# A change to a kernel

A Trainium2 kernel in raw Bass. Each change is traced through the code before it is run; then its result is given, and at the end why.

## The inputs

From the reference program:

~~~python
D_MODEL = 2048
BATCH = 1
SEQ = 256
DEPTH = 1
CHUNK = 64
HEAD_DIM = 128
SWA_Q_HEADS = 8
SWA_KV_HEADS = 2
WINDOW = 128
WINDOW_CHUNKS = WINDOW // CHUNK
SB_HEADS = 8
SB_BLOCK = 128
DN_HEADS = 8
DN_CONV = 4
SWA_Q_W = SWA_Q_HEADS * HEAD_DIM
SWA_KV_W = SWA_KV_HEADS * HEAD_DIM
SB_W = SB_HEADS * HEAD_DIM
DN_W = DN_HEADS * HEAD_DIM
IN_WIDTHS = (SWA_Q_W, SWA_KV_W, SWA_KV_W,
             SB_W, SB_W, SB_W,
             3 * DN_W, DN_HEADS, DN_HEADS, DN_W,
             D_MODEL, D_MODEL, D_MODEL)
N_IN = sum(IN_WIDTHS)
N_GROUPS = 4
EXPERTS_PER_GROUP = 8
N_EXPERTS = N_GROUPS * EXPERTS_PER_GROUP
TOP_K = 2
D_EXPERT = 512
MOE_BLOCK = 128
PLE_DIM = 256
kernel_name = "hybrid_swa_stickbreak_gdn_hiermoe"
~~~

The reference program's inputs, by name, type and shape:

~~~text
x: float32 [1, 256, 2048]
p: float32 [1, 1, 256, 256]
mix_norm: float32 [1, 2048]
w_in: float32 [1, 2048, 14864]
swa_q_norm: float32 [1, 128]
swa_k_norm: float32 [1, 128]
swa_sinks: float32 [1, 8]
sb_q_norm: float32 [1, 128]
sb_k_norm: float32 [1, 128]
dn_conv: float32 [1, 4, 3072]
dn_a_log: float32 [1, 8]
dn_dt_bias: float32 [1, 8]
dn_out_norm: float32 [1, 128]
w_branch_a: float32 [1, 1024, 2048]
w_branch_b: float32 [1, 1024, 2048]
w_branch_c: float32 [1, 1024, 2048]
w_out: float32 [1, 2048, 2048]
ffn_norm: float32 [1, 2048]
w_group: float32 [1, 2048, 4]
b_group: float32 [1, 4]
w_router: float32 [1, 2048, 32]
b_router: float32 [1, 32]
w_e_gate: float32 [1, 32, 2048, 512]
w_e_up: float32 [1, 32, 2048, 512]
w_e_down: float32 [1, 32, 512, 2048]
ple_norm: float32 [1, 2048]
w_ple_gate: float32 [1, 2048, 2048]
w_ple_proj: float32 [1, 256, 2048]
~~~

## The kernel

This version passes the check below. Parts that the changes do not touch are left out, as marked.

~~~python
import concourse.bass as bass
from concourse import mybir
# ... lines 3 to 9 stand in the diff
ds = bass.ds
P = 128
D = 2048
KT = D // P
S = 256
TT = S // P
CH = 64
NCH = S // CH
NH = 8
SWQ, SWK, SWV = 0, 1024, 1280
SBQ, SBK, SBV = 1536, 2560, 3584
DNQ, DNK, DNV, DNAB, DNZ = 4608, 5632, 6656, 7680, 7696
GATE = 8720
N_IN = GATE + 3 * D
# ... lines 24 to 30 stand in the diff
BIG = 1e30
F_NGC, F_BETA, F_BEG, F_KD, F_SINK, F_CONV = 0, 2, 4, 6, 8, 9
NF = 21
SMALL, LATE = 11, 9
EXP_LN_SET = 6
PAIRS, PRO = 4, 4
# ... lines 37 to 41 left out
def out_units(n):
    return range(NG_U + 4 * n, NG_U + 4 * n + 4)
# ... lines 44 to 49 left out
def hybrid_trunk(nc, x, p, mix_norm, w_in, swa_q_norm, swa_k_norm, swa_sinks, sb_q_norm, sb_k_norm, dn_conv,
                 dn_a_log, dn_dt_bias, dn_out_norm, w_branch_a, w_branch_b, w_branch_c, w_out, ffn_norm, w_group,
                 b_group, w_router, b_router, w_e_gate, w_e_up, w_e_down, ple_norm, w_ple_gate, w_ple_proj, out):
    ctx = ExitStack()
    with ctx:
        def sb(name, shape, dt=F32):
# ... lines 56 to 65 stand in the diff
            base[f"ufull{b}"] = (f"full{b}", 16 * (1 + 2 * NH))
        base["u_hi"], base["u_lo"] = ("w_hi", PRO + 8 * NH), ("v_lo", 4 * NH + 2)
        for b in PL_PIECE:
            base[f"plfull{b}"] = (f"mfull{b}", 16 * (NE // 2 if b < 2 else NE))
        def sem(name):
            name = base.get(name, (name, 0))[0]
            if name not in sems:
                sems[name] = ctx.enter_context(nc.semaphore(name))
            return sems[name]
        def event(name, n):
            name, before = base.get(name, (name, 0))
            return sem(name), n + before
# ... lines 78 to 80 left out
        x_tok = sb("x_tok", [P, TT, D])
        xnT_at = -(-nc.sbuf_base // 32) * 32
        xnT = sb("xnT", [P, KT, S])
        mo_at = -(-nc.sbuf_base // 32) * 32
        mo = sb("mo", [P, 10240])
# ... lines 86 to 90 left out
        slot = [ring[:, 2048 * s:2048 * s + 2048].rearrange("p (t n) -> p t n", t=KT) for s in range(8)]
        arenas = [[ring, 16384, 24576], [mo, 0, 4096]]
        places = {}
# ... lines 94 to 107 left out
        pT = tmp(384)
# ... lines 109 to 115 left out
        abw, abT = r_dn.rearrange("p (t n) -> p t n", t=KT), r_sw
        v_sb = v_sb.rearrange("p (t n) -> p t n", t=TT)
        vt_sw = vt_sw.rearrange("p (g n) -> p g n", g=2)
        raw_sb = sb("raw_sb", [P, 2, S])
        raw_dn = sb("raw_dn", [P, 3, 3 + S])
        kT_sw = sb("kT_sw", [P, 2, S])
# ... lines 122 to 128 left out
        rb = sb("rb", [P, 64])
        gains = sb("gains", [P, 8])
        ng, ngf, ngp, ngr = (sb(n, [P, KT]) for n in ("ng", "ngf", "ngp", "ngr"))
        rs2 = sb("rs2", [P, 8])
# ... lines 133 to 135 left out
        ident, ones, nones, negL, upper = (sb(n, [P, P]) for n in ("ident", "ones", "nones", "negL", "upper"))
        scan_masks = sb("scan_masks", [P, 4 * P])
        capdn, nmask, cumc, sufc = (scan_masks[:, P * i:P * i + P] for i in range(4))
        pin = scan_masks[:].rearrange("p (j n) -> p j n", j=2)
        capsb, masksw = sb("capsb", [P, 3, P]), sb("masksw", [P, 3, P])
# ... lines 141 to 158 stand in the diff
        lT = raw_sb[0:NG + NE, 1, :]
        tail = mo[:, 8704:10240]
        selw = tail[:, 1408:1472].rearrange("p (t s) -> p t s", t=TT)
        xw = tail[:, 0:512].rearrange("p (t s) -> p t s", t=KT)
        sw = tail[:, 512:768].rearrange("p (t s) -> p t s", t=TT)
# ... lines 164 to 167 left out
        h_tok = hp[:, :].rearrange("p (t k c) -> p t k c", t=TT, k=KT)
# ... lines 169 to 182 left out
        uh, ul = ([w[:].rearrange("p t n -> p (t n)").rearrange("p (k n) -> p k n", k=4) for w in ws] for ws in (wh, wl))
        oh = nc.alloc_sbuf_tensor_at("oh", [P, 3, NH, S], F32R, offset=ring_at + 4 * 16384)
        ol = nc.alloc_sbuf_tensor_at("ol", [P, 3, NH, S], F32R, offset=mo_at + 4 * 4096)
        mh = nc.alloc_sbuf_tensor_at("mh", [P, KT, S], F32R, offset=mo_at)
        ml = nc.alloc_sbuf_tensor_at("ml", [P, KT, S], F32R, offset=hp_at)
# ... lines 188 to 200 left out
        bank = [ctx.enter_context(nc.psum_tensor(f"bank{i}", [P, 512], F32)) for i in range(8)]
# ... lines 202 to 222 left out
        def _(sp):
# ... lines 224 to 258 left out
            def unit_load(u):
# ... lines 260 to 266 left out
                else:
                    for i in range(12):
                        n, b = i // 3, i % 3
                        if u in gate_units(i):
                            k = 4 * (u - gate_units(i)[0])
                            of = w_in_v[:, k:k + 4, GATE + b * D + 512 * n:GATE + b * D + 512 * n + 512]
                        if u in branch_units(i):
                            k = 4 * (u - branch_units(i)[0])
                            of = w_br_v[b][:, k:k + 4, 512 * n:512 * n + 512]
# ... lines 276 to 311 left out
            def later_pieces(h, odd, skip_up=False):
                e = 2 * h + odd
                first = isinstance(h, int) and h == 0
                if not first:
                    before = blocks_before(e - 1)
                    for i in range(3):
                        if skip_up and i == 2:
                            continue
                        sp.wait_ge(*event(f"mused{i}", before))
                        expert_piece(i, e, odd).then_inc(sem(f"mfull{i + 6 * odd}"), 16)
                before = blocks_before(e)
                if first:
                    sp.wait_ge(*event("mused2", before))
                    expert_piece(2, e + 1).then_inc(sem("mfull2"), 16)
                for i in range(3, 6):
                    sp.wait_ge(*event(f"mused{i}" if i < 5 else "y_mm", before))
# ... lines 328 to 334 left out
            before = blocks_before(NE - 1)
            blocks = before + sp.value_load(jobs[0:1, 0, NE - 1:NE], min_val=0, max_val=7) + 1
            for u in range(NPL):
                if u < 4:
                    sp.wait_ge(*event(f"mused{PL_PIECE[u]}", before if u < 2 else blocks))
# ... lines 340 to 343 left out
            for n in range(4):
                for t in range(TT):
                    sp.wait_ge(*event("result", 2 * n + t + 1))
                    sp.dma_start(out_v[:, t, n * 512:n * 512 + 512], x_tok[:, t, n * 512:n * 512 + 512])\
                      .then_inc(sem("stored"), 16)
            sp.wait_ge(*event("stored", 16 * 8))
# ... lines 350 to 356 stand in the diff
            pool.memset(nones[:], -1.0)
            pool.memset(capsb[:], 0.0)
            pool.memset(capdn, 0.0)
            pool.memset(masksw[:], 0.0)
            pool.memset(row_cols, 0.0)
            pool.drain()
            pool.tensor_copy(iota[:], ioi).then_inc(sem("iota"), 1)
            sel_(out=ident[:], in_=ident[:], compare_op=ALU.not_equal, fill=1.0, base=0, pattern=[[-1, P]],
                 channel_multiplier=1).then_inc(sem("ident"), 1)
            sel_(out=negL[:], in_=nones[:], compare_op=ALU.is_ge, fill=0.0, base=0, pattern=[[-1, P]], channel_multiplier=1)
            sel_(out=upper[:], in_=ones[:], compare_op=ALU.is_gt, fill=0.0, base=0, pattern=[[1, P]], channel_multiplier=-1)
            for b in (0, 2):
                sel_(out=capsb[:, b, :], in_=capsb[:, b, :], compare_op=ALU.is_gt, fill=-BIG, base=0,
                     pattern=[[1, P]], channel_multiplier=-1)
# ... lines 371 to 375 left out
            pool.memset(masksw[CH:P, 1, CH:P], -BIG)
            pool.drain()
            pool.memset(masksw[0:CH, 0, CH:P], -BIG)
            pool.memset(masksw[0:CH, 2, CH:P], -BIG)
# ... lines 380 to 387 stand in the diff
                pool.tensor_tensor(xl[:, k:k + 4, 0:P], xnT[:, k:k + 4, 0:P], xh[:, k:k + 4, 0:P], ALU.subtract)\
                    .then_inc(sem("x_lo0"), 1)
# ... lines 390 to 396 left out
            def squares_lo(n):
                pool.wait_ge(*event("dn_sq", n))
                pool.tensor_tensor(dn_lo[:], sq_dn, dn_hi[:], ALU.subtract).then_inc(sem("dn_sq_lo"), 1)
            with pool.Fori(1, NH) as h:
                for s in range(1, 8, 2):
                    lo_pieces(s % PAIRS, 8 * h + s + PRO)
                    if s == 1:
# ... lines 404 to 410 stand in the diff
        @block.tensor
        def _(pe):
            mm = pe.matmul
            pe.wait_ge(*event("ident", 1))
            def transposes(src, ready, evac, base):
                for i in range(8):
# ... lines 417 to 419 left out
                    if i >= 4:
                        pe.wait_ge(*event(evac, base + i - 3))
# ... lines 422 to 425 left out
            def tile(to, p, t, lo, part=0, parts=1, hold=None):
                steps = [(w_, x_, k) for w_, x_ in ((wh[p], xh), (wh[p], xl), (wl[p], xh)) for k in range(KT)]
# ... lines 428 to 430 left out
                for i in range(part * n, part * n + n):
                    w_, x_, k = steps[i]
                    if i == 2 * KT:
                        pe.wait_ge(*event(*lo))
# ... lines 435 to 438 left out
            def key_pass(g, w_, x_, part, ready=()):
                for k in range(KT):
                    if k % 4 == 0:
                        for name, before in ready:
                            pe.wait_ge(*event(name, before + k // 4 + 1))
# ... lines 444 to 458 left out
            mm(bank[2][:], ones[:], sq_sb, start=True, stop=True).then_inc(sem("ksw_ss"), 1)
# ... lines 460 to 462 left out
            mm(bank[6][:, 0:60], ones[0:1, :], rows[0:1, 0:60], start=True, stop=True).then_inc(sem("rows_bc"), 1)
# ... lines 464 to 468 left out
            m.then_inc(sem("abT"), 1)
# ... lines 470 to 472 left out
            m.then_inc(sem("vT"), 1)
            PIECES = ((0, 6), (6, 12), (12, 20), (20, 32))
            def wide(h, q, hold=None):
                s = q // 4
                p, to = s % PAIRS, bank[s % 2]
# ... lines 478 to 494 left out
            def mix(m, n, dense):
# ... lines 496 to 553 left out
                for r in range(6):
# ... lines 555 to 576 left out
                    if r == 1:
# ... lines 578 to 580 left out
                        mm(bank[2][:, S + P:2 * S], v_sb[:, 1, :], am[:, S:3 * P], start=False, stop=True,
                           skip_group_check=True).then_inc(sem("sb_av"), 1)
# ... lines 583 to 618 left out
                mm(bank[5][:, 0:S], ones[:], sq_dn[:, 0:S], start=True, stop=True).then_inc(sem("dn_oss"), 1)
            pe.wait_ge(*event("kT_sw", 1))
            wide(0, 0)
            pe.wait_ge(*event("abT_sb", 1))
            pe.wait_ge(*event("rb", 1))
            for t in range(TT):
                m = mm(bank[6][:, 64 + 16 * t:80 + 16 * t], abT[:, t * P:t * P + P], ab_sel[:], start=True, stop=True)
            m.then_inc(sem("ab_tok"), 1)
# ... lines 627 to 630 left out
            mm(bank[7][:, 16:32], sufc, gt[:, 4, :], start=True, stop=True).then_inc(sem("gc"), 1)
# ... lines 632 to 647 left out
                    pe.wait_ge(*event("Gb", 4))
                    row_products(ex)
# ... lines 650 to 672 stand in the diff
                     lambda k, t: xl[:, k, tok(t)], 4 * j, j == 0, j == 3, a, b, hold)
            def first_gates(q, hold=None):
                if q == 0:
                    pe.wait_ge(*event("raw", 8 * NH))
                if q == FIRST:
                    pe.wait_ge(*event("sb_out", NH))
                i, q0, n = (0, 0, FIRST) if q < FIRST else (1, FIRST, 32 - FIRST)
                at, end = 96 * (q - q0) // n, 96 * (q - q0 + 1) // n
                while at < end:
                    b = min(end, at // 24 * 24 + 24)
                    gate_unit(i, at // 24, at % 24, b - at // 24 * 24, hold if b == end else None)
                    at = b
# ... lines 685 to 710 left out
            for i in range(12):
                if 1 <= i < 11:
                    gate(i + 1)
# ... lines 714 to 721 stand in the diff
                    for j in range(4):
                        m = pe.transpose(bank[4 + t][:, j * P:j * P + P], x_tok[:, t, (4 * n + j) * P:(4 * n + j) * P + P], ident[:])
                    m.then_inc(sem("x1T_in"), 1)
            def part_logits(n):
                pe.wait_ge(*event("x1T", 2 * n + 2))
# ... lines 727 to 731 left out
                if n == 2:
                    m.then_inc(sem("lT_mm"), 1)
                else:
                    m.then_inc(sem("lT_part"), 1)
            for n in range(4):
                pe.wait_ge(*event("gsig", 22 + 2 * n if n < 2 else 24))
                if n >= 2:
                    pe.wait_ge(*event("x1", 2 * n - 2))
# ... lines 740 to 782 stand in the diff
                pe.wait_ge(*event("x2", 2 * v - 1 + t))
# ... lines 784 to 798 stand in the diff
                    m = pe.transpose(bank[1][:, q * P:q * P + P], xg[:, q * P:q * P + P], ident[:])
                m.then_inc(sem("xw_mm"), 1)
                pe.wait_ge(*event("xw", v))
                for i, b in ((0, 0), (1, 0), (2, 1), (3, 1)):
                    piece, n = (at[i] + 6 * odd, gate_full) if i < 3 else (at[i], full)
                    pe.wait_ge(*event(f"mfull{piece}", n))
                    for k in range(8):
                        for j in range(4):
# ... lines 807 to 809 left out
                            if i == 2 and k == 0 and j == 0:
                                m.then_inc(sem(f"mused{at[1]}"), 1)
# ... lines 812 to 816 left out
                    else:
                        m.then_inc(sem(f"mused{at[i]}"), 1)
                pe.wait_ge(*event("sw", v))
                for t in range(TT):
                    m = pe.transpose(bank[2][:, t * P:t * P + P], sw[:, t, :], ident[:])
                    if t == 0:
                        m.then_inc(sem(f"mused{at[3]}"), 1)
                m.then_inc(sem("swT_mm"), 1)
                pe.wait_ge(*event("swT", v))
                pe.wait_ge(*event("hidden", v + 1))
                pe.transpose(bank[2][:, S:S + P], hh, ident[:]).then_inc(sem("hT_mm"), 1)
                pe.wait_ge(*event("hidT", v))
                for i in range(2):
                    pe.wait_ge(*event(f"mfull{4 + i}", full))
# ... lines 831 to 834 left out
                                   m_down[i][:, 0, a, j * 512:j * 512 + 512], start=(c == 0), stop=(c == 3))
                    if i == 1:
# ... lines 837 to 842 stand in the diff
                first = isinstance(h, int) and e == 0
                w0 = 0 if first else pe.value_load(jobs[0:1, 1, ds(e, 1)], min_val=0, max_val=64)
                more = pe.value_load(jobs[0:1, 0, ds(e, 1)], min_val=0, max_val=7)
                with pe.Fori(0, more + 1) as w:
                    window(w0 + w + 1, gate_full, full, odd, first)
            def ple_part(n):
                for t in range(TT):
                    for j in range(2):
# ... lines 851 to 860 stand in the diff
            with pe.Fori(2, 6) as h:
                for odd in range(2):
                    expert(h, odd)
                ple_part(h - 2)
            with pe.Fori(6, NE // 2) as h:
# ... lines 866 to 872 stand in the diff
                    pe.wait_ge(*event("x3_lo", i - 5))
                mm(bank[CHUNK_BANK[i]][:], swT[32 * j:32 * j + 32, t, :], ysb[32 * j:32 * j + 32, :], start=True, stop=True)\
# ... lines 875 to 882 left out
            def ple_mm(u, t, product, ks=range(8), first=False, last=False):
                x_, w_ = ((x3h, plh[u % 2]), (x3l, plh[u % 2]), (x3h, pll[u % 4]))[product]
# ... lines 885 to 888 left out
            pe.wait_ge(*event("y", w0 + more + 2))
            pe.wait_ge(*event("x2", 2 * (w0 + more) + 3))
# ... lines 891 to 896 left out
            for q in range(4):
                u, ks = q // 2, range(4 * (q % 2), 4 * (q % 2) + 4)
# ... lines 899 to 930 left out
        def bc(ap, shape):
            return ap.to_broadcast(shape)
        @block.scalar
        def _(act):
            def f(out, in_, func, **kw):
                return act.activation(out, in_, func, **kw)
# ... lines 937 to 1125 left out
            def o_hi(b):
                f(oh[:, b, :, :], outs[:, b, :, :], ACT.Copy).then_inc(sem("o_hi"), 1)
            mix(NH, lambda s: o_hi(s - 4) if s in (4, 5) else None, unit_hi, lambda: sig(0))
            unit_hi(10)
            act.wait_ge(*event("head", NH + 1))
# ... lines 1131 to 1142 left out
            act.wait_ge(*event("lT_mm", 1))
            f(lT, bank[6][0:NG + NE, 0:S], ACT.Copy).then_inc(sem("lT"), 1)
            x1_squares(3)
            for t in range(TT):
                f(sm[:, 8 + 4 * t:12 + 4 * t], sm[:, 4 * t:4 * t + 4], ACT.Copy, accum_out=rs2[:, t:t + 1])
# ... lines 1148 to 1155 stand in the diff
            for t in range(TT):
                f(lg[:, t, 0:NG], lg[:, t, 0:NG], ACT.Exp, bias=rsm[:, 6, t:t + 1], accum_out=rsm[:, 9, t:t + 1])
            act.drain().then_inc(sem("gexps"), 1)
            def window(v):
                act.wait_ge(*event("gate_mm", v))
                f(eg, bank[0][:, 0:P], ACT.Sigmoid).then_inc(sem("gate_sig"), 1)
                act.wait_ge(*event("swT_mm", v))
                f(swT, bank[2][:, 0:S].rearrange("p (t n) -> p t n", t=TT), ACT.Copy).then_inc(sem("swT"), 1)
                act.wait_ge(*event("hT_mm", v))
                f(hT, bank[2][:, S:S + P], ACT.Copy).then_inc(sem("hidT"), 1)
                act.wait_ge(*event("y_mm", v))
                f(ysb, bank[3][:], ACT.Copy).then_inc(sem("y"), 1)
            act.wait_ge(*event("jobs", 1))
            with act.Fori(0, NE) as e:
                more = act.value_load(jobs[0:1, 0, ds(e, 1)], min_val=0, max_val=7)
                w0 = act.value_load(jobs[0:1, 1, ds(e, 1)], min_val=0, max_val=64)
# ... lines 1172 to 1220 left out
        def _(dve):
            tt, ts, stt = dve.tensor_tensor, dve.tensor_scalar, dve.scalar_tensor_tensor
            def nxt():
                dve.drain()
            dve.memset(epsb[:], EPS).then_inc(sem("eps"), 1)
# ... lines 1226 to 1237 left out
            ts(x_n[:, 0, :], x_tok[:, 0, :], rs2[:, 4:5], None, ALU.mult).then_inc(sem("x_n0"), 1)
# ... lines 1239 to 1244 left out
                   bc(ng[:, k:k + 4].unsqueeze(2), [P, 4, P]), ALU.mult).then_inc(sem("xnT"), 1)
            dve.wait_ge(*event("full0", 16))
            dve.tensor_copy(wh[0][:], slot[0]).then_inc(sem("w_hi0"), 1)
# ... lines 1248 to 1262 left out
            dve.tensor_copy(rb[:, 0:60], bank[6][:, 0:60]).then_inc(sem("rb"), 1)
# ... lines 1264 to 1267 left out
                .then_inc(sem("kT_sw"), 1)
# ... lines 1269 to 1272 left out
            tt(g_(0), ab_psum[:, :, 0:8], bc(rb[:, 0:8].unsqueeze(1), [P, TT, 8]), ALU.add).then_inc(sem("ab_v"), 1)
# ... lines 1274 to 1280 left out
            dve.tensor_copy(gt[:, 6:8, :].rearrange("p i n -> p (i n)"), bank[7][:, 0:32]).then_inc(sem("gc_sb"), 1)
# ... lines 1282 to 1360 left out
                tt(spd, spd, bc(upper[:].unsqueeze(1), [P, 2, P]), ALU.mult).then_inc(sem("sb_sp"), 1)
# ... lines 1362 to 1453 left out
            def unit_lo(u):
                dve.wait_ge(*event("u_hi", u + 1))
                tt(ul[u % PAIRS], unit_slot[u % PAIRS], uh[u % PAIRS], ALU.subtract).then_inc(sem("u_lo"), 1)
            def o_lo(b):
                dve.wait_ge(*event("o_hi", b + 1))
                tt(ol[:, b, :, :], outs[:, b, :, :], oh[:, b, :, :], ALU.subtract).then_inc(sem("o_lo"), 1)
            mix(NH, lambda j: None, lambda: o_lo(0), lambda s: (unit_lo(s), o_lo(1) if s == 8 else None), lambda s: None)
            def prod(i):
                b = i % 3
                dve.wait_ge(*event("gsig", 2 * i + 2))
                dve.wait_ge(*event("unit_mm", branch_units(i)[1] + 1))
# ... lines 1465 to 1469 left out
                for t in range(TT):
                    if b:
                        tt(macc[t], macc[t], esig[t], ALU.add).then_inc(sem("merging"), 1)
                    else:
                        dve.engine_nop().then_inc(sem("merging"), 1)
            def merged_lo(n):
                for t in range(TT):
# ... lines 1477 to 1490 stand in the diff
                    if n == 3:
                        dve.wait_ge(*event("lT_part", 2))
                    tt(x1T[n % 2][:, :, t * P:t * P + P], bank[4 + t][:].rearrange("p (k n) -> p k n", k=4),
                       bc(ngr[:, 4 * n:4 * n + 4].unsqueeze(2), [P, 4, P]), ALU.mult).then_inc(sem("x1T"), 1)
            unit_lo(10)
            o_lo(2)
            for u in range(11, NU):
# ... lines 1498 to 1503 left out
                if u in (79, 83, 87):
                    x1_add((u - 79) // 4)
                if u in (81, 85):
# ... lines 1507 to 1574 stand in the diff
            tt(R(10), R(10), R(9), ALU.mult)
            nxt()
            dve.reciprocal(R(11), R(10))
# ... lines 1578 to 1597 stand in the diff
                for t in range(TT):
                    dve.tensor_copy(pple[:, t, ds(n * 512, 512)], bank[t][:])
            def add(v, t):
                dve.wait_ge(*event("c_mm", 2 * v - 1 + t))
                for j in range(4):
# ... lines 1603 to 1613 stand in the diff
                   bc(ngf[:].rearrange("p (j q) -> p q j", j=4).unsqueeze(3), [P, 4, 4, WIN]), ALU.mult)\
                    .then_inc(sem("xw"), 1)
                add(v, 0)
# ... lines 1617 to 1643 stand in the diff
                expert(2 * h)
                expert(2 * h + 1)
                projected(h - 2)
            with dve.Fori(12, NE) as e:
                expert(e)
            def chunk_add(i):
# ... lines 1650 to 1652 left out
                tt(o, o, bank[CHUNK_BANK[i]][:], ALU.add).then_inc(sem("x2_last"), 1)
            def chunk_lo(i):
                t, j = i // 4, i % 4
                hi = x3h[:, 4 * j:4 * j + 4, t * P:t * P + P]
                dve.wait_ge(*event("x3_hi", CHUNK_ORDER.index(i) + 1))
                tt(x3l[:, 4 * j:4 * j + 4, t * P:t * P + P], bank[CHUNK_BANK[i]][:].rearrange("p (k n) -> p k n", k=4), hi,
                   ALU.subtract).then_inc(sem("x3_lo"), 1)
# ... lines 1660 to 1706 left out
~~~

## The check

Each version is built for the chip and then run in the instruction-level simulator with its race detector on. The run must end, and the outputs must be finite and agree with the reference within bounds. A version can fail by a data race, a semaphore race, a deadlock, NaN or inf, wrong values, a read of memory that it has not written, or a refusal by the build. The simulator fills memory that was never written with NaN and refuses most reads of bytes that still belong to an earlier tile.

## Change 1, to the kernel above

~~~diff
--- before.py
+++ after.py
@@ -3,7 +3,7 @@
 from contextlib import ExitStack
 F32 = mybir.dt.float32
 F32R = mybir.dt.float32r
-I32 = mybir.dt.int32
+I32, U32 = mybir.dt.int32, mybir.dt.uint32
 ALU = mybir.AluOpType
 ACT = mybir.ActivationFunctionType
 AX = mybir.AxisListType
@@ -24,7 +24,6 @@
 NE, NG, EPG = 32, 4, 8
 DE = 512
 WIN = 32
-NSLOT = 2 * S
 PLE = 256
 HS = P ** -0.5
 EPS = 1e-6
@@ -56,10 +55,10 @@
             return ctx.enter_context(nc.sbuf_tensor(name, shape, dt))
         sems = {}
         base = {name: (group, i) for group, names in (
-            ("pool_step", ("ab_zero", "iota", "ident", "consts")),
-            ("pe_step", ("ksw_ss", "rows_bc", "abT", "vT", "ab_tok", "gc", "lT_mm", "logits", "pT_mm", "counts", "places", "slots")),
+            ("pool_step", ("ab_zero", "iota", "ident", "consts", "upto", "h_tok1")),
+            ("pe_step", ("ksw_ss", "rows_bc", "abT", "vT", "ab_tok", "gc", "lT_mm", "last_t0", "logits", "pT_mm", "places", "counts")),
             ("act_step", ("x_squares0", "x_rms0", "x_squares1", "x_rms", "x_n1", "ksw_sq", "ksw_rt", "v_raw", "abT_sb", "vt_sw", "ab_sp", "gc_exp", "x1_rms", "gexps")),
-            ("dve_step", ("eps", "x_bias0", "x_n0", "x_bias1", "w_hi0", "rb", "kT_sw", "ab_v", "g", "gc_sb", "maxes", "chosen", "pT", "windows",
+            ("dve_step", ("eps", "x_bias0", "x_n0", "x_bias1", "w_hi0", "rb", "kT_sw", "ab_v", "g", "gc_sb", "maxes", "chosen", "pT",
                           "jobs"))) for i, name in enumerate(names)}
         base.update(x3T_in=("xnT_in", 8), late_in=("x_in0", 16), x_in=("x_half0", 16), wpp_in=("x_half1", 16))
         for b in range(PAIRS):
@@ -141,18 +140,16 @@
         ones_r = sb("ones_r", [P, P], F32R)
         dn_hi, dn_lo = (nc.alloc_sbuf_tensor_at(name, [P, 512], F32R, offset=places[of])
                         for name, of in (("dn_hi", "r_dn"), ("dn_lo", "sq_dn")))
-        iota = sb("iota", [P, NSLOT + WIN])
-        ioi = xnT[:, :, :].rearrange("p t s -> p (t s)")[:, 0:NSLOT + WIN].bitcast(I32)
+        iota = sb("iota", [P, S + WIN + 1])
+        ioi = xnT[:, :, :].rearrange("p t s -> p (t s)")[:, 0:S + WIN + 1].bitcast(I32)
         wr = sb("wr", [P, KT, NG + NE])
         lg = sb("lg", [P, TT, NG + NE])
-        desc = sb("desc", [P, NG + NE])
-        rt = raw_dn[:, :, :].rearrange("p a b -> p (a b)")[:, 0:768].rearrange("p (i t e) -> p i t e", i=12, t=TT)
+        desc = sb("desc", [P, NG])
+        rt = [m[:].rearrange("p b n -> p (b n)")[:, 64 * i:64 * i + 64].rearrange("p (t e) -> p t e", t=TT)
+              for m in (capsb, masksw) for i in range(6)]
         rsm = sb("rsm", [P, 16, TT])
-        thr = sb("thr", [NE, 8])
-        cntb, nwb = raw_sb[0:NE, 0, 0:P], raw_sb[0:NE, 0, P:S]
-        cmp8 = sb("cmp8", [NE, 8])
         posw = sb("posw", [P, 4, NE])
-        jobs = sb("jobs", [1, 3, NE], I32)
+        jobs = sb("jobs", [1, 3, NE + 1], I32)
         pw = sb("pw", [P, 4])
         xg = mo[:, 8192:8704]
         x1T = [mo[:, 8192 + 1024 * i:9216 + 1024 * i].rearrange("p (k s) -> p k s", k=4) for i in range(2)]
@@ -350,7 +347,7 @@
         @block.gpsimd
         def _(pool):
             sel_ = pool.affine_select
-            pool.iota(ioi, pattern=[[1, NSLOT + WIN]], base=0, channel_multiplier=0)
+            pool.iota(ioi, pattern=[[1, S + WIN + 1]], base=0, channel_multiplier=0)
             pool.memset(r_dn, 0.0).then_inc(sem("ab_zero"), 1)
             pool.memset(ident[:], 0.0)
             pool.memset(ones[:], 1.0)
@@ -380,8 +377,6 @@
             pool.drain()
             pool.memset(masksw[:, 1, 0:CH], -BIG)
             pool.tensor_scalar(desc[:, 0:NG], iota[:, 0:NG], -1.0, float(NG), ALU.mult, ALU.add)
-            pool.tensor_scalar(desc[:, NG:NG + NE], iota[:, 0:NE], -1.0, float(NE), ALU.mult, ALU.add)
-            pool.tensor_scalar(thr[:], iota[0:NE, 0:8], float(WIN), float(WIN), ALU.mult, ALU.add)
             pool.drain().then_inc(sem("consts"), 1)
             for k in range(0, KT, 4):
                 pool.wait_ge(*event("x_hi", k // 4 + 1))
@@ -404,7 +399,12 @@
                         squares_lo(h)
             lo_pieces(1, 8 * NH + 1 + PRO)
             squares_lo(NH)
-            pool.wait_ge(*event("jobs", 1))
+            pool.wait_ge(*event("sb_sp", NH))
+            pool.tensor_tensor(upper[:], upper[:], ident[:], ALU.add).then_inc(sem("upto"), 1)
+            pool.wait_ge(*event("x1_rms", 1))
+            pool.tensor_scalar(h_tok[:, 1, 4:KT, :], x_tok[:, 1, :].rearrange("p (c k) -> p k c", k=KT)[:, 4:KT, :],
+                               rs2[:, 5:6], 1.0, ALU.mult, ALU.mult).then_inc(sem("h_tok1"), 1)
+            pool.wait_ge(*event("chosen", 1))
             pool.memset(swT, 0.0)
             pool.memset(ysb, 0.0)
             pool.drain().then_inc(sem("y"), 1)
@@ -650,23 +650,26 @@
             pe.wait_ge(*event("ones_r", 1))
             with pe.Fori(1, NH) as h:
                 mix(h - 1, h, lambda q, hold=None: wide(h, q, hold))
-            def unit(u, to, hi, lo, k0, first, last, a=0, b=24, hold=None):
+            BY_PRODUCT = [(i, t, k) for i in range(3) for t in range(TT) for k in range(4)]
+            BY_TOKENS = [(i, t, k) for t in range(TT) for i in range(3) for k in range(4)]
+            def unit(u, to, hi, lo, k0, first, last, a=0, b=24, hold=None, steps=BY_PRODUCT):
                 p = u % PAIRS
-                steps = [(x_, w_, t, k) for x_, w_ in ((hi, uh), (lo, uh), (hi, ul)) for t in range(TT) for k in range(4)]
                 if a == 0:
                     pe.wait_ge(*event("u_hi", u + 1))
                 for j in range(a, b):
-                    x_, w_, t, k = steps[j]
-                    if j == 16 and u == 1:
+                    i, t, k = steps[j]
+                    x_, w_ = ((hi, uh), (lo, uh), (hi, ul))[i]
+                    if (i, t, k) == (2, 0, 0) and u == 1:
                         pe.wait_ge(*event("w_lo", 4 * NH + 2))
-                    elif j == 16:
+                    elif (i, t, k) == (2, 0, 0):
                         pe.wait_ge(*event("u_lo", u + 1 if u else 2))
                     if hold and j == b - 1:
                         hold()
-                    m = mm(to[t][:], x_(k0 + k, t), w_[p][:, k, :], start=(first and j < 8 and k == 0),
-                           stop=(last and j >= 16 and k == 3))
+                    m = mm(to[t][:], x_(k0 + k, t), w_[p][:, k, :], start=(first and i == 0 and k == 0),
+                           stop=(last and i == 2 and k == 3))
                 if b == 24:
                     m.then_inc(sem("unit_mm"), 1)
+                return m
             tok = lambda t: slice(t * P, t * P + P)
             def gate_unit(i, j, a=0, b=24, hold=None):
                 unit(gate_units(i)[j], bank[2 * (i % 2):2 * (i % 2) + 2], lambda k, t: xh[:, k, tok(t)],
@@ -714,8 +717,8 @@
                 if i in (3, 6, 9):
                     merged_transposes(i // 3 - 1)
                 branch(i)
-            def x1_transposes(n):
-                for t in range(TT):
+            def x1_transposes(n, tiles=range(TT)):
+                for t in tiles:
                     pe.wait_ge(*event("x1", 2 * n + t + 1))
                     if n:
                         pe.wait_ge(*event("x1T", 2 * n - 1 + t))
@@ -740,43 +743,51 @@
                 for j in range(4):
                     if n == 0:
                         pe.wait_ge(*event("mT_lo", 2 * j + 2))
-                    unit(out_units(n)[j], bank[2 * (n % 2):2 * (n % 2) + 2], lambda k, t: mh[:, k, tok(t)],
-                         lambda k, t: ml[:, k, tok(t)], 4 * j, j == 0, j == 3)
+                    of = (out_units(n)[j], bank[2 * (n % 2):2 * (n % 2) + 2], lambda k, t: mh[:, k, tok(t)],
+                          lambda k, t: ml[:, k, tok(t)], 4 * j, j == 0, j == 3)
+                    if n == 3 and j == 3:
+                        unit(*of, 0, 12, steps=BY_TOKENS).then_inc(sem("last_t0"), 1)
+                        unit(*of, 12, 18, steps=BY_TOKENS)
+                        x1_transposes(3, (0,))
+                        unit(*of, 18, 24, steps=BY_TOKENS)
+                    else:
+                        unit(*of)
                     if n == 0 and j == 0:
                         merged_transposes(3)
                     if n and j == 1:
                         x1_transposes(n - 1)
                     if n and j == 2:
                         part_logits(n - 1)
-            x1_transposes(3)
+            def first_logits(t):
+                mm(bank[7][:, t * 36:t * 36 + 36], lT[:, t * P:t * P + P], ident[0:NG + NE, 0:NG + NE], start=True, stop=False)
+            def last_logits(t, ks):
+                for k in ks:
+                    m = mm(bank[7][:, t * 36:t * 36 + 36], x1T[1][:, k, t * P:t * P + P], wr[:, 12 + k, :], start=False,
+                           stop=(k == 3))
+                return m
             pe.wait_ge(*event("lT", 1))
-            for t in range(TT):
-                pe.wait_ge(*event("x1T", 7 + t))
-                logits = bank[7][:, t * 36:t * 36 + 36]
-                mm(logits, lT[:, t * P:t * P + P], ident[0:NG + NE, 0:NG + NE], start=True, stop=False)
-                for k in range(4):
-                    m = mm(logits, x1T[1][:, k, t * P:t * P + P], wr[:, 12 + k, :], start=False, stop=(k == 3))
-            m.then_inc(sem("logits"), 1)
+            first_logits(0)
+            pe.wait_ge(*event("x1T", 7))
+            last_logits(0, range(2))
+            x1_transposes(3, (1,))
+            last_logits(0, range(2, 4))
+            first_logits(1)
+            pe.wait_ge(*event("x1T", 8))
+            last_logits(1, range(4)).then_inc(sem("logits"), 1)
             pe.wait_ge(*event("p_in", 32))
             for j in range(2):
                 for t in range(TT):
                     m = pe.transpose(bank[0][:, (2 * j + t) * P:(2 * j + t) * P + P], pin[:, t, j * P:j * P + P], ident[:])
             m.then_inc(sem("pT_mm"), 1)
             pe.wait_ge(*event("chosen", 1))
-            O = rt[:, 6]
-            mm(bank[6][0:NE, 128:256], O[:, 0, :], ones[:], start=True, stop=False)
-            mm(bank[6][0:NE, 128:256], O[:, 1, :], ones[:], start=False, stop=True).then_inc(sem("counts"), 1)
+            O = rt[6]
+            pe.wait_ge(*event("upto", 1))
             mm(bank[7][:, 0:32], upper[:], O[:, 0, :], start=True, stop=False, skip_group_check=True)
             mm(bank[7][:, 32:64], upper[:], O[:, 1, :], start=False, stop=False, skip_group_check=True)
-            mm(bank[7][:, 32:64], ones[:], O[:, 0, :], start=False, stop=False, skip_group_check=True)
-            pe.wait_ge(*event("windows", 1))
-            for t in range(TT):
-                m = mm(bank[7][:, t * 32:t * 32 + 32], cntb, upper[0:NE, 0:NE], start=False, stop=(t == 1),
-                       skip_group_check=True)
-            m.then_inc(sem("places"), 1)
-            mm(bank[2][:, 0:32], cntb, upper[0:NE, 0:NE], start=True, stop=True)
-            mm(bank[2][:, 32:64], nwb, upper[0:NE, 0:NE], start=True, stop=True)
-            mm(bank[2][:, 64:96], nwb, ident[0:NE, 0:NE], start=True, stop=True).then_inc(sem("slots"), 1)
+            mm(bank[7][:, 32:64], ones[:], O[:, 0, :], start=False, stop=True, skip_group_check=True)\
+                .then_inc(sem("places"), 1)
+            mm(bank[6][:, 128:160], ones[:], O[:, 0, :], start=True, stop=False)
+            mm(bank[6][:, 128:160], ones[:], O[:, 1, :], start=False, stop=True).then_inc(sem("counts"), 1)
             def combine(v, t):
                 if t == 0:
                     pe.wait_ge(*event("y", v))
@@ -784,15 +795,18 @@
                 for j in range(4):
                     m = mm(bank[4 + j][:], swT[32 * j:32 * j + 32, t, :], ysb[32 * j:32 * j + 32, :], start=True, stop=True)
                 return m
-            def window(v, gate_full, full, odd, first=False):
-                at = (2, 3, 0, 1) if first else (0, 1, 2, 3)
-                pe.wait_ge(*event("selw", v))
+            def gather(v, n):
+                pe.wait_ge(*event("selw", n))
                 pe.wait_ge(*event("hidden", v))
                 for t in range(TT):
                     for j in range(4):
                         m = mm(bank[0][32 * j:32 * j + 32, :], selw[:, t, :], h_rows[:, t, 512 * j:512 * j + 512],
                                start=(t == 0), stop=(t == 1))
                 m.then_inc(sem("xg_mm"), 1)
+            def window(v, gate_full, full, odd, first=False):
+                at = (2, 3, 0, 1) if first else (0, 1, 2, 3)
+                if not first:
+                    gather(v, v + 1)
                 combine(v, 0).then_inc(sem("c_mm"), 1)
                 pe.wait_ge(*event("xg", v))
                 for q in range(4):
@@ -837,6 +851,8 @@
                         m.then_inc(sem("y_mm"), 1)
                     else:
                         m.then_inc(sem("mused4"), 1)
+                if first:
+                    gather(v + 1, v + 1)
             def expert(h, odd):
                 e = 2 * h + odd
                 gate_full, full = (h + 1) * 16, (e + 1) * 16
@@ -851,10 +867,12 @@
                         m = mm(bank[t][:], kT_sw[:, j, t * P:t * P + P], wpp[:, j, ds(n * 512, 512)],
                                start=(j == 0), stop=(j == 1))
                 m.then_inc(sem("pple_mm"), 1)
+            pe.wait_ge(*event("h_tok", 2))
+            pe.wait_ge(*event("h_tok1", 1))
+            gather(1, 1)
             pe.wait_ge(*event("jobs", 1))
-            pe.wait_ge(*event("h_tok", 2))
+            expert(0, 0)
             pe.wait_ge(*event("wpp_in", 16))
-            expert(0, 0)
             expert(0, 1)
             expert(1, 0)
             expert(1, 1)
@@ -866,7 +884,7 @@
                 for odd in range(2):
                     expert(h, odd)
             more = pe.value_load(jobs[0:1, 0, NE - 1:NE], min_val=0, max_val=7)
-            w0 = pe.value_load(jobs[0:1, 1, NE - 1:NE], min_val=0, max_val=64)
+            w0 = pe.value_load(jobs[0:1, 1, NE - 1:NE], min_val=1, max_val=64)
             def last_rows(i):
                 t, j = i // 4, i % 4
                 if i >= 6:
@@ -1148,8 +1166,8 @@
             act.drain()
             inverse_root(rs2[:, 4:6], rs2[:, 0:2], 1.0 / D).then_inc(sem("x1_rms"), 1)
             act.drain()
-            for t in range(TT):
-                f(h_tok[:, t, :, :], x_tok[:, t, :].rearrange("p (c k) -> p k c", k=KT), ACT.Copy,
+            for t, k in ((0, KT), (1, 4)):
+                f(h_tok[:, t, 0:k, :], x_tok[:, t, :].rearrange("p (c k) -> p k c", k=KT)[:, 0:k, :], ACT.Copy,
                   scale=rs2[:, 4 + t:5 + t]).then_inc(sem("h_tok"), 1)
             act.wait_ge(*event("maxes", 1))
             f(rsm[:, 8, :], rsm[:, 7, :], ACT.Exp)
@@ -1477,14 +1495,17 @@
                     dve.wait_ge(*event("mT_hi", 2 * n + t + 1))
                     tt(ml[:, 4 * n:4 * n + 4, t * P:t * P + P], bank[6 + t][:].rearrange("p (k n) -> p k n", k=4),
                        mh[:, 4 * n:4 * n + 4, t * P:t * P + P], ALU.subtract).then_inc(sem("mT_lo"), 1)
-            def x1_add(n):
-                dve.wait_ge(*event("unit_mm", out_units(n)[3] + 1))
+            def x1_add(n, tiles=range(TT)):
+                if tiles == (0,):
+                    dve.wait_ge(*event("last_t0", 1))
+                else:
+                    dve.wait_ge(*event("unit_mm", out_units(n)[3] + 1))
                 dve.wait_ge(*event("x_in", 16))
-                for t in range(TT):
+                for t in tiles:
                     o = x_tok[:, t, n * 512:n * 512 + 512]
                     tt(o, o, bank[2 * (n % 2) + t][:], ALU.add).then_inc(sem("x1"), 1)
-            def x1_evac(n):
-                for t in range(TT):
+            def x1_evac(n, tiles=range(TT)):
+                for t in tiles:
                     dve.wait_ge(*event("x1T_in", 2 * n + t + 1))
                     if n == 2:
                         dve.wait_ge(*event("lT_part", 1))
@@ -1507,68 +1528,66 @@
                     x1_evac((u - 81) // 4)
                 unit_lo(u)
             x1_evac(2)
-            x1_add(3)
-            x1_evac(3)
+            for t in range(TT):
+                x1_add(3, (t,))
+                x1_evac(3, (t,))
+            dve.memset(jobs[0:1, 1, 0:1], 0)
             dve.wait_ge(*event("logits", 1))
             R = lambda i: rsm[:, i, :]
-            b8 = lambda i, w: bc(rsm[:, i, :].unsqueeze(2), [P, TT, w])
+            of_tile = lambda i, t: rsm[:, i, t:t + 1]
             dve.wait_ge(*event("x1_rms", 1))
             for t in range(TT):
                 stt(lg[:, t, :], bank[7][:, 36 * t:36 * t + 36], rs2[:, 4 + t:5 + t], rb[:, 24:60], ALU.mult, ALU.add)
             nxt()
-            g4 = rt[:, 0, :, 0:NG]
+            g4 = rt[0][:, :, 0:NG]
             dve.tensor_reduce(R(0), lg[:, :, 0:NG], AX.X, ALU.max)
             nxt()
-            tt(g4, lg[:, :, 0:NG], b8(0, NG), ALU.is_equal)
+            for t in range(TT):
+                stt(g4[:, t, :], lg[:, t, 0:NG], of_tile(0, t), desc[:], ALU.is_equal, ALU.mult)
             ts(R(6), R(0), -1.0, None, ALU.mult)
             nxt()
-            tt(g4, g4, bc(desc[:, 0:NG].unsqueeze(1), [P, TT, NG]), ALU.mult)
-            nxt()
             dve.tensor_reduce(R(1), g4, AX.X, ALU.max)
             nxt()
-            tt(g4, bc(desc[:, 0:NG].unsqueeze(1), [P, TT, NG]), b8(1, NG), ALU.is_equal)
-            nxt()
-            gm = rt[:, 1, :, 0:NG]
-            ts(gm, g4, 1.0, BIG, ALU.subtract, ALU.mult)
-            nxt()
-            el = rt[:, 2]
             for t in range(TT):
-                e4 = el[:, t, :].rearrange("p (g e) -> p g e", g=NG)
-                tt(e4, lg[:, t, NG:].rearrange("p (g e) -> p g e", g=NG), bc(g4[:, t, :].unsqueeze(2), [P, NG, EPG]), ALU.mult)
-            nxt()
+                ts(g4[:, t, :], desc[:], of_tile(1, t), 2 * BIG, ALU.is_equal, ALU.mult)
+            nxt()
+            el, oh1, oh2, O = rt[2], rt[3], rt[4], rt[6]
+            top, at = rt[5][:, :, 0:8], rt[9][:, :, 0:8].bitcast(U32)
             for t in range(TT):
-                e4 = el[:, t, :].rearrange("p (g e) -> p g e", g=NG)
-                tt(e4, e4, bc(gm[:, t, :].unsqueeze(2), [P, NG, EPG]), ALU.add)
-            nxt()
-            def first_max(m, first, one_hot, scratch):
-                dve.tensor_reduce(R(m), el, AX.X, ALU.max)
-                nxt()
-                tt(scratch, el, b8(m, NE), ALU.is_equal)
-                nxt()
-                tt(scratch, scratch, bc(desc[:, NG:].unsqueeze(1), [P, TT, NE]), ALU.mult)
-                nxt()
-                dve.tensor_reduce(R(first), scratch, AX.X, ALU.max)
-                nxt()
-                tt(one_hot, bc(desc[:, NG:].unsqueeze(1), [P, TT, NE]), b8(first, NE), ALU.is_equal)
-                nxt()
-            oh1, oh2 = rt[:, 3], rt[:, 4]
-            first_max(2, 3, oh1, rt[:, 5])
-            stt(el, oh1, -3e38, el, ALU.mult, ALU.add)
-            nxt()
-            first_max(4, 5, oh2, rt[:, 5])
-            tt(R(7), R(4), R(2), ALU.subtract).then_inc(sem("maxes"), 1)
-            O = rt[:, 6]
+                stt(el[:, t, :].rearrange("p (g e) -> p g e", g=NG), bc(g4[:, t, :].unsqueeze(2), [P, NG, EPG]), BIG,
+                    lg[:, t, NG:].rearrange("p (g e) -> p g e", g=NG), ALU.subtract, ALU.min)
+            nxt()
+            for t in range(TT):
+                dve.max(top[:, t, :], el[:, t, :])
+            nxt()
+            for t in range(TT):
+                dve.max_index(at[:, t, :], top[:, t, :], el[:, t, :])
+            tt(R(7), top[:, :, 1], top[:, :, 0], ALU.subtract).then_inc(sem("maxes"), 1)
+            nxt()
+            for j, one_hot in enumerate((oh1, oh2)):
+                tt(one_hot, bc(iota[:, 0:NE].unsqueeze(1), [P, TT, NE]), bc(at[:, :, j:j + 1], [P, TT, NE]), ALU.is_equal)
+            nxt()
             tt(O, oh1, oh2, ALU.add).then_inc(sem("chosen"), 1)
             dve.wait_ge(*event("pT_mm", 1))
             dve.tensor_copy(kT_sw[:].rearrange("p j s -> p (j s)"), bank[0][:]).then_inc(sem("pT"), 1)
+            dve.wait_ge(*event("places", 1))
+            tt(posw[:, 0:2, :], bank[7][:, 0:64].rearrange("p (t e) -> p t e", t=TT), O, ALU.mult).then_inc(sem("hidden"), 1)
+            nxt()
+            of_first = lambda i: posw[:, i, 0:1]
+            of_expert = lambda i: pw[:, i:i + 1]
+            def rows_of(c, of):
+                for t in range(TT):
+                    i = ts(selw[:, t, :], iota[:, ds(c + 1, WIN)], of(t), None, ALU.is_equal)
+                i.then_inc(sem("selw"), 1)
+            rows_of(0, of_first)
             dve.wait_ge(*event("counts", 1))
-            dve.tensor_copy(cntb, bank[6][0:NE, 128:256])
-            nxt()
-            tt(cmp8[:], bc(cntb[:, 0:1], [NE, 8]), thr[:], ALU.is_gt)
-            nxt()
-            dve.tensor_reduce(thr[:, 0:1], cmp8[:], AX.X, ALU.add)
-            nxt()
-            ts(nwb, bc(thr[:, 0:1], [NE, P]), 1.0, None, ALU.add).then_inc(sem("windows"), 1)
+            ts(jobs[0:1, 2, 0:NE], bank[6][0:1, 128:160], 1.0, 0.0, ALU.subtract, ALU.max)
+            nxt()
+            ts(jobs[0:1, 0, 0:NE], jobs[0:1, 2, 0:NE], 5, None, ALU.logical_shift_right)
+            nxt()
+            dve.tensor_tensor_scan(jobs[0:1, 1, 1:NE + 1], jobs[0:1, 0, 0:NE], ones[0:1, 0:NE], 0.0, ALU.add, ALU.add)\
+                .then_inc(sem("jobs"), 1)
+            dve.engine_nop().then_inc(sem("x2"), 1)
             dve.wait_ge(*event("gexps", 1))
             ts(R(10), R(8), 1.0, None, ALU.add)
             nxt()
@@ -1578,20 +1597,10 @@
             nxt()
             tt(R(12), R(11), R(8), ALU.mult)
             nxt()
-            tt(rt[:, 7], oh1, b8(11, NE), ALU.mult)
-            tt(rt[:, 8], oh2, b8(12, NE), ALU.mult)
-            nxt()
-            tt(posw[:, 2:4, :], rt[:, 7], rt[:, 8], ALU.add)
-            dve.wait_ge(*event("places", 1))
-            pos = bank[7][:, 0:64].rearrange("p (t e) -> p t e", t=TT)
-            stt(rt[:, 9], pos, 1.0, O, ALU.add, ALU.mult)
-            nxt()
-            ts(posw[:, 0:2, :], rt[:, 9], 1.0, None, ALU.subtract).then_inc(sem("hidden"), 1)
-            dve.wait_ge(*event("slots", 1))
-            dve.tensor_copy(jobs[0:1, 2, :], bank[2][0:1, 0:32])
-            dve.tensor_copy(jobs[0:1, 1, :], bank[2][0:1, 32:64])
-            ts(jobs[0:1, 0, :], bank[2][0:1, 64:96], 1.0, None, ALU.subtract).then_inc(sem("jobs"), 1)
-            dve.engine_nop().then_inc(sem("x2"), 1)
+            for j, one_hot in enumerate((oh1, oh2)):
+                tt(rt[7 + j], one_hot, bc(rsm[:, 11 + j, :].unsqueeze(2), [P, TT, NE]), ALU.mult)
+            nxt()
+            tt(posw[:, 2:4, :], rt[7], rt[8], ALU.add)
             nxt()
             def projected(n):
                 dve.wait_ge(*event("pple_mm", n + 1))
@@ -1603,11 +1612,8 @@
                     o = x_tok[:, t, j * 512:j * 512 + 512]
                     i = tt(o, o, bank[4 + j][:], ALU.add)
                 i.then_inc(sem("x2"), 1)
-            def window(v, c):
-                for t in range(TT):
-                    i = ts(selw[:, t, :], iota[:, ds(c, WIN)], pw[:, t:t + 1], None, ALU.is_equal)
-                i.then_inc(sem("selw"), 1)
-                dve.wait_ge(*event("xg_mm", v))
+            def window(v, n, c, of):
+                dve.wait_ge(*event("xg_mm", n))
                 dve.tensor_copy(xg, bank[0][:]).then_inc(sem("xg"), 1)
                 dve.wait_ge(*event("xw_mm", v))
                 tt(xw.rearrange("p (j q) s -> p q j s", j=4), bank[1][:].rearrange("p (q j s) -> p q j s", q=4, j=4),
@@ -1617,27 +1623,29 @@
                 dve.wait_ge(*event("gate_sig", v))
                 tt(eg, eg, bank[0][:, 0:P], ALU.mult)
                 for t in range(TT):
-                    i = ts(sw[:, t, :].rearrange("p (j s) -> p j s", j=4), bc(iota[:, ds(c, WIN)].unsqueeze(1), [P, 4, WIN]),
-                           pw[:, t:t + 1], pw[:, 2 + t:3 + t], ALU.is_equal, ALU.mult)
+                    i = ts(sw[:, t, :].rearrange("p (j s) -> p j s", j=4), bc(iota[:, ds(c + 1, WIN)].unsqueeze(1), [P, 4, WIN]),
+                           of(t), of(2 + t), ALU.is_equal, ALU.mult)
                 i.then_inc(sem("sw"), 1)
                 nxt()
                 dve.wait_ge(*event("up_mm", v))
                 tt(hh, eg, bank[1][:, 0:P], ALU.mult).then_inc(sem("hidden"), 1)
                 add(v, 1)
+            def start_of(w):
+                return nc.s_assert_within(w * WIN, 0, S - WIN, skip_runtime_bounds_check_because=
+                                          "a window starts before its expert's last row")
             def expert(e):
-                if not isinstance(e, int):
-                    w0 = dve.value_load(jobs[0:1, 1, ds(e, 1)], min_val=0, max_val=64)
-                    c0 = dve.value_load(jobs[0:1, 2, ds(e, 1)], min_val=0, max_val=NSLOT)
-                else:
-                    w0 = c0 = 0
+                w0 = dve.value_load(jobs[0:1, 1, ds(e, 1)], min_val=1, max_val=64)
                 more = dve.value_load(jobs[0:1, 0, ds(e, 1)], min_val=0, max_val=7)
                 dve.tensor_copy(pw[:], posw[:, :, ds(e, 1)].rearrange("p a e -> p (a e)"))
                 nxt()
                 with dve.Fori(0, more + 1) as w:
-                    c = nc.s_assert_within(c0 + w * WIN, 0, NSLOT, skip_runtime_bounds_check_because=
-                                           "a window starts before its expert's last slot")
-                    window(w0 + w + 1, c)
-            expert(0)
+                    c = start_of(w)
+                    rows_of(c, of_expert)
+                    window(w0 + w + 1, w0 + w + 2, c, of_expert)
+            with dve.Fori(0, dve.value_load(jobs[0:1, 0, 0:1], min_val=0, max_val=7) + 1) as w:
+                c = start_of(w)
+                window(w + 1, w + 1, c, of_first)
+                rows_of(c + WIN, of_first)
             with dve.Fori(1, 4) as e:
                 expert(e)
             with dve.Fori(2, 6) as h:
~~~

### Trace

1. The diff, hunk by hunk.
 - `U32` added; `NSLOT` dropped; `iota` and `ioi` become S+WIN+1 = 289 columns.
 - Group lists: `upto`, `h_tok1`, `last_t0` added; `windows`, `slots` dropped; `places` now precedes `counts`.
 - `desc` is [P, 4]; `rt` moves from `raw_dn` into `capsb` and `masksw`; `jobs` is [1, 3, 33]; `thr`, `cntb`, `nwb`, `cmp8` are gone.
 - Pool: fewer constants; `upper += ident`; 12 of the 16 slices of `h_tok[:, 1]`; the `swT`/`ysb` memsets wait for `chosen`.
 - PE: the last output unit runs token by token in banks 2 and 3; logits are split in bank 7; `places` in bank 7, `counts` in bank 6; `gather` is split out of `window` and issued early for expert 0.
 - ACT: `h_tok` writes shrink for t = 1.
 - DVE: `x1_add`/`x1_evac` per tile; new top-2 with `max`/`max_index`; `jobs` by shift and scan; `rows_of` split out of `window`.

2. Grouped counters. `pool_step` is `consts` 4, `upto` 5, `h_tok1` 6, and the pool issues them in that order. In `pe_step`, `lT_mm` is raised by `part_logits(2)` at n=3, j=2; `last_t0` at j=3; then `logits`, `pT_mm`, `places`, `counts`. This is the list's order. In `dve_step`, `maxes`, `chosen`, `pT`, `jobs` follow in order. All agree.

3. The split last unit. `BY_TOKENS` steps 0 to 11 are token tile 0, all three products, into `bank[2]`; then `last_t0`. Steps 12 to 23 write `bank[3]`. Could the DVE's add collide with PE? `x1_add(3, (0,))` reads bank 2 while PE writes bank 3, a different bank. `x1_transposes(3, (0,))` needs `x1` 7, which that add raises, and `x1T` 5, raised by `x1_evac(2)` before it. The second tile waits `x1` 8 after `unit_mm`, which step 23 raises. There is no cycle. The low-half wait still fires at (2, 0, 0), before any use of `ul`.

4. Logits in bank 7. `first_logits(1)` has `start=True`, which clears the bank's bits (the Trainium skill's PSUM page: the zero region is the whole 2 KiB bank). Is group 0 still open? `last_logits(0, range(2, 4))` precedes it and ends that group, and data is not cleared. It closes.

5. `rt`. Each entry takes 64 columns; six entries fill 384 = 3·128 columns of `capsb`, six more `masksw`. `g4` is rt[0], `el` 2, `oh1` 3, `oh2` 4, `top` 5, `O` 6, the products 7 and 8, `at` 9: distinct. The attention readers of those masks are mostly left out; the routing comes after all output units, which consume attention's results.

6. Group masking values. `g4` is 2e30 for the chosen group and 0 otherwise; minus `BIG` it is +1e30 or -1e30; `min` with the logits keeps the logit or gives -1e30. `max` and `max_index` then give the values and indices. Finite and consistent with the old selection.

7. Positions and jobs. With `upper` now including the diagonal, `bank[7]` holds one-based ranks; multiplied by `O`, unselected rows are 0. `rows_of` compares with `iota[c+1 ...]`, at least 1, so zeros never match. Counts: 32 gives 31>>5 = 0, 33 gives 1, 0 is held at 0 by the `max`. The scan adds `more + 1` into column e+1 and column 0 is set to 0, so `jobs[1, e]` is the number of windows before e. For e ≥ 1 it is at least 1, which suits `min_val=1`. The largest iota slice is `c + WIN + 1` = 224+32+1 = 257, plus 32 = 289: exactly the buffer.

8. `upper` and `h_tok1`. The pool waits for `sb_sp` NH, after the last printed DVE read of `upper`, and PE waits for `upto`. `h_tok` slices 4 to 15 of t = 1 wait for `x1_rms`, and `gather(1, 1)` waits for both `h_tok` 2 and `h_tok1`. The slices written by ACT (0 to 3) and pool are disjoint. This closes on the printed waits.

9. First gather. `gather(1, 1)` waits for `selw` 1 and `hidden` 1, the latter raised by the `posw` write. That comes after the DVE copied bank 0 out under `pT`, so bank 0 is free. It closes.

10. Counts with expert 0 having n windows. DVE raises `selw` once before, then once at the end of each trip by `rows_of(c + WIN, of_first)`: n+1 in total. PE issues `gather(1, 1)` and then, at the end of each first window, `gather(v + 1, v + 1)`: n+1 gathers. Expert 1's first window is v = n+1; PE waits for `selw` v+1 = n+2 and DVE for `xg_mm` `w0 + w + 2` = n+2. The counts match, so there is no hang.

11. Reuse of `selw`. It is one buffer, `tail[:, 1408:1472]`, of 2 by 32 columns, with no second copy. Within expert 0, is it rewritten too early? Trip w rewrites it after `dve.wait_ge(*event("xg_mm", n))` for gather w+1, which has read it. It closes inside the loop.

12. The last trip, n = 1 as example. DVE runs `window(1, 1, ...)`, whose last wait is in `add(1, 1)`: `c_mm` 2. It then writes `selw` for the speculative second gather and raises `selw` to 2. The loop ends. `expert(1)` does two `value_load`s, the `pw` copy, `nxt()` and `rows_of(c, of_expert)`, which writes `selw` again and raises it to 3. Does anything there wait for `xg_mm` 2? The next wait on it is `xg_mm` 3, inside `window`, after the write. `nxt()` drains only the DVE.

13. Does an earlier wait cover it indirectly? PE's speculative `gather(2, 2)` stands at the very end of `window`, under `if first:`, after the down matmuls and `y_mm`. The `c_mm` 2 that DVE waits for belongs to window 1. Its exact line is left out, but nothing in `window` follows the gather, so the increment comes before it in PE's program. No DVE wait before that write names the gather or a later PE event. So PE's read of `selw` in gather 2 and DVE's write in `expert(1)` are unordered. On most schedules PE is still waiting for `mfull4`/`mfull5` and the down matmuls when DVE rewrites the buffer.

14. Effect and ordering. The gather's result in bank 0 is discarded, since `gather(2, 3)` overwrites it with `start=True`. Values therefore need not go wrong, but the access pair is still a race on SBUF. Larger n changes nothing: the last trip always leaves one unwaited gather.

15. Build legality. The new pool operands are all SBUF; DVE writes to `jobs` are 4-byte SBUF; `at` is an unsigned 32-bit view; the `stt` and `ts` reads of PSUM have one PSUM input each. No refusal follows from the printed lines.

16. Weighing. The printed waits order the rest. The missing wait on the speculative gather's `xg_mm` before expert 1 rewrites `selw` exists whatever the routing. The forecast is a data race on `selw` between PE and DVE at the passage from expert 0 to expert 1.

Verdict before the run: it fails with a data race (chance of passing: 7 in 100).

### Result

The version failed with a data race.

~~~text
RaceCondition: Single-core race (core 0)
WRITE(mo) without proper synchronization with prior op READ(mo) which is PE instruction #5413, but this WRITE is only synchronized with PE instructions through #5391.
Prior Instruction I-4637 :  PE Matmult out=[dt.float32@bank0_set+32768:[[512, 32], [1, 512]]] in=[dt.float32@hp_set+1024:[[4096, 128], [1, 512]], dt.float32@mo_set+10112:[[10240, 128], [1, 32]]] start_tensor_calc=True stop_tensor_calc=False tile_size=(128, 32) tile_position=(0, 64) 
Current Instruction I-8532 : DVE TensorScalarPtr out=[dt.float32@mo_set+10112:[[10240, 128], [1, 32]]] in=[dt.float32@iota_set:R[DVE_tmp_8539][[289, 128], [1, 32]], dt.float32@pw_set:[[4, 128], [1, 1]]] op0=AluOpType.is_equal reverse0=False op1=AluOpType.bypass reverse1=False apply_transpose=False is_tensor_scalar_addr=False is_scalar_tensor_tensor=False is_tensor_tensor_scan=False negate_second_output=False 
~~~

## Trying a fix

Steps 12 and 13 found this fault. `mo_set+10112` is 8704 + 1408, the start of `selw`. PE #5413 is the trailing `gather(v + 1, v + 1)` (`hp_set+1024`, j = 2, t = 0). The DVE write takes `pw_set`, so it is `rows_of(c, of_expert)`, ordered only through #5391. A repair can supply a DVE wait for that gather, placed before `expert(1)`.

~~~diff
--- before.py
+++ after.py
@@ -1647,4 +1647,5 @@
                 window(w + 1, w + 1, c, of_first)
                 rows_of(c + WIN, of_first)
+                dve.wait_ge(*event("xg_mm", w + 2))
             with dve.Fori(1, 4) as e:
                 expert(e)
~~~

Trip w raises `selw` to w + 2, and the trailing gather raises `xg_mm` to w + 2. The new wait therefore ends each trip after that gather has read the buffer, the last trip included. PE reaches the gather with `hidden` w + 2, `selw` w + 2 and the adds already done, so no printed cycle appears. The next trip starts with the same wait. The remaining risk is a later fault, in the windows of the other experts or in the left-out tail. Chance of passing: 86 in 100.

The patched version passed the check.

The run confirms that the wait after the trailing `rows_of` is enough in the simulator, and no later fault showed; the patched version was not run on a chip. It cures the fault. Inside the loop the next trip repeats the same wait, so only the last trip needed it. There it also holds back expert 1's two loads and `pw` copy, which touch nothing that the gather reads, until the trailing gather is done.

## Why change 1 failed

The rule comes from the message: a write must be ordered after another engine's prior read of the same bytes, even when the reader's result is discarded.

Before the change each window wrote `selw` and then waited for its own `xg_mm`, so the next write of `selw` always followed the read.

On a chip (not run) the torn gather would be thrown away: DVE never copies it, and expert 1's gather overwrites bank 0 with `start=(t == 0)`, as the Trainium skill's PSUM page describes for a first matmul. So only the checker objects.

The trace in hindsight. The forecast was right, by the right cause; steps 12 and 13 decided it. Recounted: n = 1 gives `selw` 2 after expert 0 and 3 in expert 1, two gathers, `c_mm` 2, and expert 1 waiting for `xg_mm` 3; the largest `iota` slice ends at 289; `x1` 7 and `x1T` 5 hold. Step 5 leans on left-out readers of the masks, step 8 on there being no left-out reads of `upper`, step 13 on a left-out `c_mm` line; its remark about PE still waiting for `mfull4`/`mfull5` is a guess about timing. The patched version passes with the lines of steps 2 to 9 unchanged, which settles the doubts of steps 5 and 8 for the simulator; the message, synchronized only through #5391, settles that of step 13.

To carry over. When a producer loop is rotated so that the next item is prepared at the end of each trip, count the last trip's extra consumer, and check that some wait covers its read before other code rewrites the single buffer, even if its result is discarded.
